# A change to a kernel

A Trainium2 kernel in Tile. Each change is traced through the code before it is run; then its result is given, and at the end why.

## The inputs

From the reference program:

~~~python
D_MODEL = 2048
BATCH = 1
SEQ = 256
DEPTH = 1
MEM_LEN = 256
D_FF = 5632
CONV_CH = 1536
CONV_WIDTH = 31
MLA_HEADS = 12
Q_LORA = 512
KV_LORA = 512
QK_NOPE = 128
QK_ROPE = 64
QK_DIM = QK_NOPE + QK_ROPE
V_HEAD = 128
MEM_HEADS = 4
MEM_HEAD_DIM = 256
N_BRANCH = 3
ROPE_THETA = 10000.0
EPS = 1e-6
Q_BLOCK = 128
IN_SIZES = (2 * CONV_CH, Q_LORA, KV_LORA, QK_ROPE, MEM_HEADS * MEM_HEAD_DIM, N_BRANCH * D_MODEL)
IN_COLS = 2 * CONV_CH + Q_LORA + KV_LORA + QK_ROPE + MEM_HEADS * MEM_HEAD_DIM + N_BRANCH * D_MODEL
kernel_name = "hybrid_gated_conformer_mla_memory_layer"
_first_inputs = setup_inputs
~~~

The reference program's inputs, by name, type and shape:

~~~text
x: float32 [1, 256, 2048]
mem: float32 [1, 256, 2048]
positions: int32 [1, 256]
g_ffn1: float32 [1, 2048]
w_ffn1_gu: float32 [1, 2048, 11264]
w_ffn1_down: float32 [1, 5632, 2048]
g_mix: float32 [1, 2048]
w_in: float32 [1, 2048, 11328]
b_gate: float32 [1, 6144]
conv_w: float32 [1, 31, 1536]
conv_b: float32 [1, 1536]
conv_ln_g: float32 [1, 1536]
conv_ln_b: float32 [1, 1536]
w_conv_out: float32 [1, 1536, 2048]
g_q_a: float32 [1, 512]
w_uq: float32 [1, 512, 2304]
g_kv_a: float32 [1, 512]
w_ukv: float32 [1, 512, 3072]
g_qnorm: float32 [1, 192]
g_knorm: float32 [1, 192]
w_mla_out: float32 [1, 1536, 2048]
g_mem: float32 [1, 2048]
w_mem_kv: float32 [1, 2048, 2048]
g_mqnorm: float32 [1, 256]
g_mknorm: float32 [1, 256]
w_mem_out: float32 [1, 1024, 2048]
w_out: float32 [1, 2048, 2048]
g_ffn2: float32 [1, 2048]
w_ffn2_gu: float32 [1, 2048, 11264]
w_ffn2_down: float32 [1, 5632, 2048]
~~~

## The kernel

This version passes the check below. Parts that the changes do not touch are left out, as marked.

~~~python
import heapq
import math
from contextlib import ExitStack
import numpy as np
import concourse.bass as bass
import concourse.tile as tile
from concourse import mybir
from concourse._compat import with_exitstack
from concourse.masks import make_identity
F32 = mybir.dt.float32
F32R = mybir.dt.float32r
I32 = mybir.dt.int32
# ... lines 13 to 15 left out
P = 128
D = 2048
# ... lines 18 to 20 left out
CONV_W = 31
# ... lines 22 to 25 left out
MEM_HEADS = 4
MEM_HD = 256
# ... lines 28 to 30 left out
CB = 512
NCB = D // CB
# ... lines 33 to 37 left out
IN_MQ = IN_KPE + QK_ROPE
IN_GATE = IN_MQ + MEM_HEADS * MEM_HD
# ... lines 40 to 42 left out
PAIRS = D // (2 * P)
HALF = D_FF // (4 * P)
SEVEN = (0, 2, 4)
N7 = len(SEVEN)
# ... lines 47 to 59 left out
class Layer:
    def __init__(self, ctx, tc, d, out):
# ... lines 62 to 68 left out
        self.mp = pool(name="mp", bufs=4, space=bass.MemoryType.PSUM)
        self.n = 0
        self.slots = self.rings = self.place_of_g = None
        self.pin_dma = True
        self.clock = 0.0
# ... lines 74 to 79 stand in the diff
        order = {t: [i for i, n in enumerate(names) if n == t] for t in dict.fromkeys(names)}
        if self.rings is not None:
            for t, w in (("raw", "raw"), ("h", "wh"), ("l", "wl")):
                last = {i: -1 for i in order[t]}
                for age, j in enumerate(self.rings[w]):
                    if self.where[j] in last:
                        last[self.where[j]] = age
                order[t].sort(key=last.get)
        self.places([n for _, n in FFN_PLACES])
        self.rings, self.place_of_g = order, None
# ... lines 90 to 114 left out
    def slot(self, tag, shape, dt, name=None):
        ring = self.rings[tag]
        i = ring.pop(0)
        ring.append(i)
        return self.at(i, shape, dt, name or tag)
    def gen2(self, at, shape, dt=F32, name="g"):
        return self.at(self.place_of_g[at], shape, dt, name)
    def nm(self, s):
        self.n += 1
        return f"{s}_{self.n}"
    def gen(self, shape, dt=F32, name="g"):
        return self.gp.tile([P] + list(shape), dt, tag="gen", name=self.nm(name))
    def const(self, shape, dt=F32, name="c"):
        n = self.nm(name)
        return self.cst.tile(shape, dt, tag=n, name=n)
    def small(self, shape, name="st"):
        return self.sp.tile([P] + list(shape), F32, tag="small", bufs=24, name=self.nm(name))
    def acc(self):
        return self.accp.tile([P, CB], F32, tag="acc", name=self.nm("acc"))
    def misc(self):
        return self.mp.tile([P, CB], F32, tag="misc", name=self.nm("misc"))
    def junk(self):
        return self.sp.tile([P, CB], F32, tag="junk", bufs=2, name=self.nm("junk"))
    def defer(self, chunks, fn):
        self.n += 1
# ... lines 140 to 147 stand in the diff
    def flush(self):
        self.until(lambda: not self.due)
    def pinned(self, ins, pin=False):
        return self.tc.keep_in_program_order(ins) if pin or self.pin else ins
    def chunk(self, W, k0, kk, c0, N):
        nc = self.nc
        raw = self.slot("raw", [kk, N], F32)
        nc.sync.dma_start(out=raw, in_=W[k0 * P:(k0 + kk) * P, c0:c0 + N].rearrange("(k p) c -> p k c", p=P))
        wh = self.slot("wh", [kk, N], F32R)
        self.pinned(nc.scalar.copy(wh, raw))
# ... lines 158 to 164 stand in the diff
        ahead = list(ahead)
# ... lines 166 to 171 stand in the diff
                st, sp = kt == 0, kt == nk - 1
                for tt in range(2):
                    t = slice(tt * P, tt * P + P)
                    nc.tensor.matmul(ps[tt], xh[:, t], wh[:, j, :], start=st, stop=False)
                    nc.tensor.matmul(ps[tt], xl[:, t], wh[:, j, :], start=False, stop=False)
                    nc.tensor.matmul(ps[tt], xh[:, t], wl[:, j, :], start=False, stop=sp)
            self.tick(kk * N / 1024.0)
        return ps
    def rsqrt_mean(self, ss, n, dim, out=None):
        gp = self.nc.gpsimd
        v = self.small([n], "v")
        gp.tensor_scalar(out=v, in0=ss, scalar1=1.0 / dim, scalar2=EPS, op0=ALU.mult, op1=ALU.add)
        r = self.small([n], "r") if out is None else out
        gp.tensor_tensor(out=r, in0=v, in1=self.mhalf[:, :n], op=ALU.pow)
        return r
    def sumsq(self, acc_ap, src, scale=1.0, pin=False):
# ... lines 188 to 192 left out
        self.pinned(self.nc.scalar.activation(out=j[:, :n], in_=src, func=AF.Square, scale=scale,
                                              accum_out=acc_ap), pin)
    def split_from(self, h, l, src, scale=None):
        nc = self.nc
        if scale is None:
            self.pinned(nc.scalar.copy(h, src))
            self.pinned(nc.vector.tensor_tensor(out=l, in0=src, in1=h.bitcast(F32), op=ALU.subtract))
        else:
            self.pinned(nc.scalar.activation(out=h, in_=src, func=AF.Identity, scale=scale))
            self.pinned(nc.vector.scalar_tensor_tensor(out=l, in0=src, scalar=scale, in1=h.bitcast(F32),
                                                       op0=ALU.mult, op1=ALU.subtract))
    def block_T(self, src, gain, delay=0.0, step=0.0):
        nc = self.nc
        t = {"left": 2}
        def piece(j0):
            if j0 == 0:
                t["h"] = self.gen([4, S], F32R, "tH")
                t["l"] = self.gen([4, S], F32R, "tL")
            h, l = t["h"], t["l"]
# ... lines 212 to 219 stand in the diff
            else:
                for j in range(2):
                    self.split_from(h[:, j0 + j, :], l[:, j0 + j, :], ps[:, j, :], gain(j0 + j))
            t["left"] -= 1
        for i in range(2):
            if delay + i * step > 0:
                self.defer(delay + i * step, lambda i=i: piece(2 * i))
            else:
                piece(2 * i)
        return t
    def xT_fn(self, blocks):
        def get(kt):
            t = blocks[kt // 4]
            self.until(lambda: t["left"] < 2 - kt % 4 // 2)
            return t["h"][:, kt % 4, :], t["l"][:, kt % 4, :]
        return get
    def stats(self, xs, dim, delay, step=1.0, pin=False, t=None):
        t = {} if t is None else t
        ss = self.small([2, len(xs)], "ss")
        def one(c):
            for tt in range(2):
                self.sumsq(ss[:, tt, c:c + 1], xs[c][:, tt], pin=pin)
        def last():
            t["r"] = self.finish_stats(ss, dim)
        for c in range(len(xs)):
            self.defer(delay + step * c, lambda c=c: one(c))
        self.defer(delay + step * len(xs), last)
        return t
    def get(self, t, key="r"):
        self.until(lambda: key in t)
        return t[key]
    def setup(self):
        nc, d = self.nc, self.d
        self.ident = self.const([P, P], name="ident")
# ... lines 254 to 262 stand in the diff
        o, spans = 0, []
        for r in rows:
            n = r.shape[0] // P
            eng.dma_start(out=st[o:o + n, :P], in_=r.rearrange("(n p) -> n p", p=P))
            spans.append((o, n))
            o += n
        return st, total, spans
    def turn_rows(self, st, total, spans, name):
# ... lines 271 to 278 stand in the diff
        self.rows = self.load_rows(
            [d["g_mix"], d["g_ffn2"], d["conv_ln_g"], d["conv_ln_b"], d["conv_b"], d["g_q_a"],
             d["g_kv_a"], d["g_qnorm"][0:P], d["g_knorm"][0:P], d["g_mqnorm"], d["g_mknorm"]], nc.gpsimd)
        self.taps = []
        for b in range(3):
            st = self.gen([CB], F32, "taps")
            nc.gpsimd.dma_start(out=st[:CONV_W, :], in_=d["conv_w"][:, b * CB:(b + 1) * CB])
            self.taps.append(st)
    def setup_mixer(self):
        nc, d = self.nc, self.d
        (self.g_mix, self.g_ffn2, self.ln_g, self.ln_b, self.cv_b, self.g_q_a, self.g_kv_a,
         gqn, gkn, gmq, gmk) = self.turn_rows(*self.rows, "gains")
        self.g_nope = self.const([P, 1], name="g_nope")
# ... lines 292 to 295 left out
        for b in range(3):
            st = self.taps[b]
# ... lines 298 to 312 left out
    def rope_tables(self):
# ... lines 314 to 324 left out
        W = self.gen([16, 2, H2], F32, "rope")
# ... lines 326 to 361 left out
        for nmq in ("g_qnorm", "g_knorm"):
# ... lines 363 to 366 left out
            for half in range(2):
                hs_ = slice(half * H2, (half + 1) * H2)
                ho_ = slice((1 - half) * H2, (2 - half) * H2)
# ... lines 370 to 375 left out
    def pair_chunk(self, W3, pr, cs, seven, step=4):
        nc = self.nc
        ka = slice(2 * pr * P, (2 * pr + 1) * P)
        kb = slice((2 * pr + 1) * P, (2 * pr + 2) * P)
        raw = self.slot("raw", [4, CB], F32)
        def split(src, tags, n, step):
# ... lines 382 to 387 stand in the diff
                                                    op=ALU.subtract))
            return [(h[:, i], l[:, i]) for i in range(n)]
        if not seven:
            for i, k in enumerate((ka, kb)):
                if step == 1:
                    for g in range(2):
                        self.pinned(nc.sync.dma_start(out=raw[:, 2 * i + g], in_=W3[k, g, cs]), self.pin_dma)
                else:
                    self.pinned(nc.sync.dma_start(out=raw[:, 2 * i:2 * i + 2], in_=W3[k, :, cs]), self.pin_dma)
            return split(raw, "hl", 4, step)
        nc.sync.dma_start(out=raw[:, 0:2], in_=W3[ka, :, cs])
        nc.sync.dma_start(out=raw[:, 2], in_=W3[kb, 1, cs])
        nc.sync.dma_start(out=raw[:, 3], in_=W3[kb, 0, cs])
        t = self.slot("t", [3, CB], F32)
        add = lambda o, x, y: nc.vector.tensor_tensor(out=o, in0=x, in1=y, op=ALU.add)
        add(t[:, 0:2], raw[:, 0:2], raw[:, 1:3])
        add(raw[:, 1], t[:, 0], raw[:, 2])
        add(t[:, 2], raw[:, 1], raw[:, 3])
        b11, t2, b22, b21 = split(raw, "hl", 4, 4)
        t1, t3, t4 = split(t, ("th", "tl"), 3, 3)
        return b11, t2, t1, t3, b21, t4, b22
# ... lines 409 to 411 left out
        nc.tensor.matmul(ps, xh, wh, start=st, stop=False)
        nc.tensor.matmul(ps, xl, wh, start=False, stop=False)
        nc.tensor.matmul(ps, xh, wl, start=False, stop=sp)
# ... lines 415 to 430 left out
    def pair_forms(self, xn, pr, g, seven):
        nc = self.nc
        ps = self.misc().rearrange("p (j t) -> p j t", j=4)
        o = 2 * (pr % 2)
        for j, (k, tt) in enumerate(((0, 0), (0, 1), (1, 1), (1, 0))):
            nc.tensor.transpose(ps[:, j], xn[:, tt, (o + k) * P:(o + k + 1) * P], self.ident)
# ... lines 437 to 443 stand in the diff
                    left=[n8 + n7] * 3 + [n8], done7=0, rest=rest)
    def put(self, q, i, x, w, last):
        self.mul(q["F"][i], x, w, i not in q["begun"], last)
        q["begun"].add(i)
# ... lines 448 to 452 left out
        for i, k, g, tt in sorted(todo) if last else todo:
            self.put(q, i, f[k][tt], w[2 * k + g], k == 1 and left[i] == 0)
    def seven(self, q, w, f):
# ... lines 456 to 459 left out
        st = q["done7"] == 0
# ... lines 461 to 466 left out
        if q["done7"] == N7:
# ... lines 468 to 470 left out
            if q["rest"] is not None:
                q["rest"](q["E"])
    def remainders(self, q):
        nc, v = self.nc, self.nc.vector
        p1, q6, p5, p7 = q["Q"]
        q["E"] = e = [self.gen([2, CB], F32, "E") for _ in range(2)]
        nc.scalar.copy(e[0][:, 0], p1)
        v.tensor_tensor(out=e[0][:, 1], in0=q6, in1=e[0][:, 0], op=ALU.subtract)
# ... lines 479 to 490 stand in the diff
                nxt = chunk(n + 1)
            elif end is not None:
                end()
            if seven:
                self.seven(q, w, f)
            else:
                self.eight(q, w, f, last)
            w = nxt
            self.tick(4.0)
            after(q)
    def plain_run(self, W3, cs, blocks, after):
        get = self.xT_fn(blocks)
        def forms(pr):
# ... lines 504 to 510 left out
    def mixed_run(self, W3, cs, forms, after):
        q = self.lazy(lambda: self.quad(PAIRS - N7, N7))
        return [(q, pr, pr in SEVEN, forms.__getitem__, W3, cs, pr == PAIRS - 1,
                 lambda q, pr=pr: after(pr, q)) for pr in range(PAIRS)]
    def prepare(self, forms, xs, c, gain, rstd_):
        rstd = self.get(rstd_)
        for tt in range(2):
            self.nc.scalar.activation(out=xs[c][:, tt], in_=xs[c][:, tt], func=AF.Identity, scale=rstd[:, tt:tt + 1])
        for pr in (2 * c, 2 * c + 1):
            forms[pr] = self.pair_forms(xs[c], pr, gain, pr in SEVEN)
    def lazy(self, make):
        got = []
        def get():
            if not got:
                got.append(make())
            return got[0]
        return get
    def ffn(self, W, forms, W_down, load, done, blocks=None, xs=None, gain=None, rstd_=None, between=None):
# ... lines 529 to 540 left out
        def after(b, pos, q):
# ... lines 542 to 548 left out
            F, E = q["F"], q["E"]
            if E is None:
                rstd = self.get(rstd_)
# ... lines 552 to 570 left out
        units = []
# ... lines 572 to 579 left out
        ys = {}
        def hidden(m):
# ... lines 582 to 584 left out
            pr = half // 2 * HALF + p
# ... lines 586 to 588 left out
        def rest(g):
            def add(E):
                for c in (0, 1):
                    nc.vector.scalar_tensor_tensor(out=ys[2 * g + c], in0=E[c], scalar=0.5, in1=ys[2 * g + c],
                                                   op0=ALU.mult, op1=ALU.add)
# ... lines 594 to 597 left out
        for r, (g, half) in enumerate(runs):
            V = W_down[:, g * 2 * CB:(g + 1) * 2 * CB].rearrange("k (g f) -> k g f", g=2)
# ... lines 600 to 616 left out
                    nc.vector.scalar_tensor_tensor(out=y[:, tt], in0=q["F"][2 * c + tt], scalar=0.5, in1=y[:, tt],
                                                   op0=ALU.mult, op1=ALU.add)
# ... lines 619 to 625 left out
    def gains(self, name, c):
        g = getattr(self, name)
        return lambda j: g[:, 4 * c + j:4 * c + j + 1]
    def run(self):
# ... lines 630 to 633 left out
        self.ffn_stage()
        mem_v = d["mem"].rearrange("(t p) c -> p t c", p=P)
        ms, memT, xs, forms = [], [], [], {}
        rmem, rstd = {}, {}
        self.kvd = [self.dp.tile([P, 2, CB], F32, tag=f"kv{c}", name=f"kv{c}") for c in range(NCB)]
        self.ssk = self.const([P, 2, 2, 2], name="ssmk")
        def load_in(to, v, c):
            x = self.gen([2, CB], F32, "x")
            n = CB // 2 if to is ms and c == 0 else CB
            for o in range(0, CB, n):
                self.pinned(nc.sync.dma_start(out=x[:, :, o:o + n], in_=v[:, :, c * CB + o:c * CB + o + n]), True)
            to.append(x)
        def turn_m(c):
# ... lines 647 to 653 stand in the diff
            if n in (0, 2, 4):
                turn_m(n // 2 + 1)
            if n == 2:
                self.stats(ms, D, 0.1, 2.0, True, rmem)
            if 3 <= n < 3 + NCB:
                load_in(xs, x_v, n - 3)
            if n == 6:
                self.stats(xs, D, 0.1, 2.0, True, rstd)
            if n in (9, 11, 13, 14):
                self.prepare(forms, xs, {9: 0, 11: 1, 13: 2, 14: 3}[n], self.g_ffn1, rstd)
            if pos < PAIRS - 1:
                return
            r = self.get(rmem)
            kv = []
            for c in range(2):
                t = self.gen([2, CB], F32, "mkv")
                kv.append(t)
                for tt in range(2):
                    nc.scalar.activation(out=t[:, tt], in_=q["F"][2 * c + tt], func=AF.Identity,
                                         scale=r[:, tt:tt + 1])
                nc.gpsimd.dma_start(out=self.kvd[2 * g + c], in_=t)
# ... lines 675 to 683 stand in the diff
            units += self.plain_run(W3[:, g], slice(0, CB), memT, lambda pos, q, g=g: mem_unit(g, pos, q))
        xd = [self.dp.tile([P, 2, CB], F32, tag=f"xd{c}", name=f"xd{c}") for c in range(NCB)]
        xd2 = [self.dp.tile([P, 2, CB], F32, tag=f"xe{c}", name=f"xe{c}") for c in range(NCB)]
        xm, bm = [None] * NCB, [None] * NCB
        rmix = {}
        def residual(v):
            def load(c):
                x = self.gen([2, CB], F32, "x")
                nc.gpsimd.dma_start(out=x, in_=v(c))
                return x
            return load
        def done1(c, x):
            nc.gpsimd.dma_start(out=xd[c], in_=x)
            xm[c] = x
            bm[c] = self.block_T(x, self.gains("g_mix", c), *((24.0, 2.0) if c < 2 else (1.0, 1.0)))
            if c == NCB - 1:
                self.stats(xm, D, 2.5, 1.0, t=rmix)
        units += self.ffn(d["w_ffn1_gu"], forms, d["w_ffn1_down"], residual(lambda c: x_v[:, :, c * CB:(c + 1) * CB]),
                          done1, between=(self.load_mixer, self.setup_mixer))
        units += self.mixer_in(bm, xm, rmix)
        ahead = []
        def end1():
# ... lines 706 to 732 stand in the diff
        W = d["w_in"]
        forms = {}
        dram = lambda n: self.dp.tile([P, 2, CB], F32, tag=n, name=n)
        self.mq = []
        self.ssq = self.const([P, 2, 2, 2], name="ssmq")
        self.kpe = self.const([P, 2, QK_ROPE], name="kpe")
        self.sskp = self.const([P, 2, 1], name="sskp")
# ... lines 740 to 746 stand in the diff
        def key_weights():
            raw = self.gen([D // P, QK_ROPE], F32, "kraw")
            nc.gpsimd.dma_start(out=raw, in_=W[:, IN_KPE:IN_KPE + QK_ROPE].rearrange("(k p) c -> p k c", p=P))
            h, l = kw["w"] = [self.gen([D // P, QK_ROPE], F32R, "kw") for _ in range(2)]
            self.split_from(h, l, raw)
        def key(rstd):
            h, l = kw["w"]
            ps = self.misc()[:, :2 * QK_ROPE].rearrange("p (t c) -> p t c", t=2)
            for tt in range(2):
                for kt in range(D // P):
                    x = [a[:, tt * P:tt * P + P] for a in get(kt)]
                    self.mul(ps[:, tt], x, (h[:, kt], l[:, kt]), kt == 0, kt == D // P - 1)
            kpe, krot, H2 = self.kpe, self.krot, QK_ROPE // 2
            for tt in range(2):
                nc.vector.tensor_scalar(out=kpe[:, tt], in0=ps[:, tt], scalar1=rstd[:, tt:tt + 1], scalar2=None,
# ... lines 762 to 767 left out
            nc.vector.tensor_tensor(out=krot, in0=krot, in1=t, op=ALU.add)
        def queries(pos, q):
            if pos == 0:
                key_weights()
            if PAIRS - 5 <= pos < PAIRS - 1:
# ... lines 773 to 779 stand in the diff
                for tt in range(2):
                    nc.scalar.activation(out=m[:, tt], in_=q["F"][2 * c + tt], func=AF.Identity,
                                         scale=rstd[:, tt:tt + 1])
            key(rstd)
            for h in range(MEM_HEADS):
                self.defer(4.0 + 4 * h, lambda h=h: self.head_sumsq(self.ssq, self.mq, h))
        def total(q, c, out):
            for tt in range(2):
                nc.vector.tensor_tensor(out=out[:, tt], in0=q["F"][2 * c + tt], in1=q["E"][c][:, tt], op=ALU.add)
        def latents(pos, q):
            if pos < PAIRS - 1:
# ... lines 791 to 805 left out
        def gate(n, pos, q):
            if pos == PAIRS - 4:
                off = n * 2 * CB
                bias = self.gen([2, CB], F32, "bg")
                nc.gpsimd.dma_start(out=bias, in_=d["b_gate"][off:off + 2 * CB].partition_broadcast(P)
                                    .rearrange("p (c f) -> p c f", c=2))
                for c in range(2):
                    E = q["E"][c]
                    nc.vector.tensor_tensor(out=E, in0=E, in1=bias[:, c:c + 1].to_broadcast([P, 2, CB]), op=ALU.add)
            if pos < PAIRS - 1:
                return
            for c in range(2):
                g = self.gen([2, CB], F32, "gate")
                total(q, c, g)
                nc.scalar.activation(out=g, in_=g, func=AF.Tanh, scale=0.5)
                nc.gpsimd.dma_start(out=self.gd[divmod(2 * n + c, NCB)], in_=g)
        V = lambda c0: W[:, c0:c0 + 2 * CB].rearrange("k (g f) -> k g f", g=2)
        one = slice(0, CB)
        units = self.plain_run(V(IN_MQ), one, blocks, queries)
        units += self.mixed_run(V(IN_CQ), one, forms, latents)
        Wc = W[:, 0:2 * CONV_CH].rearrange("k (g f) -> k g f", g=2)
# ... lines 827 to 836 stand in the diff
        for a in aT:
            nc.gpsimd.memset(a[:, :, 0:PAD], 0.0)
        for b in range(3):
            a = self.gen([2, CB], F32, "ca")
            nc.gpsimd.dma_start(out=a, in_=self.ad[b])
            def piece(j0, a, b):
                ps = self.misc().rearrange("p (j t) -> p j t", j=2)
                for j in range(2):
                    for tt in range(2):
                        nc.tensor.transpose(ps[:, j, tt * P:(tt + 1) * P],
                                            a[:, tt, (j0 + j) * P:(j0 + j + 1) * P], self.ident)
                for j in range(2):
                    ch = 4 * b + j0 + j
                    dst = aT[ch // 3][:, ch % 3, :]
                    nc.scalar.copy(dst[:, PAD:], ps[:, j])
                    nc.scalar.activation(out=ys[ch // 4][:, ch % 4], in_=dst[:, 0:S], func=AF.Identity,
                                         scale=self.cw[:, ch, 0:1], bias=self.cv_b[:, ch:ch + 1])
            for i in range(2):
                self.defer(2.5 + 1.4 * b + 0.7 * i, lambda i=i, a=a, b=b: piece(2 * i, a, b))
        kv = []
        for c in range(NCB):
            t = self.gen([2, CB], F32, "mkv")
            nc.gpsimd.dma_start(out=t, in_=self.kvd[c])
            kv.append(t)
        cqT, ckvT = self.lat
        omT = self.mem_attention(self.mq, kv[:2], kv[2:], self.ssq, self.ssk)
        oT = [None] * 3
        merged = [None] * NCB
        def gate(i, c):
# ... lines 866 to 874 stand in the diff
                nc.vector.scalar_tensor_tensor(out=t, in0=g[:, tt], scalar=1.0, in1=ps[tt],
                                               op0=ALU.add, op1=ALU.mult)
                nc.vector.tensor_tensor(out=merged[c][:, tt], in0=t, in1=merged[c][:, tt], op=ALU.add)
        for c in range(NCB):
            g = gate(2, c)
            ps = self.linear(d["w_mem_out"], c * CB, CB, self.xT_fn(omT), 8)
            m = merged[c] = self.gen([2, CB], F32, "merged")
# ... lines 882 to 897 stand in the diff
        def norm():
            ss = self.small([2], "ssl")
            for tt in range(2):
                self.sumsq(ss[:, tt:tt + 1], c[:, tt])
            self.rsqrt_mean(ss, 2, LORA, rr)
        self.defer(3.0, norm)
# ... lines 904 to 914 stand in the diff
            nc.vector.tensor_tensor(out=t, in0=t, in1=tiles[2], op=ALU.add)
            nc.vector.tensor_tensor(out=t[:, 0:2], in0=t[:, 0:2], in1=t[:, 2:4], op=ALU.add)
            nc.vector.tensor_tensor(out=t[:, 0], in0=t[:, 0], in1=t[:, 1], op=ALU.add)
            ps = self.misc()
            nc.tensor.matmul(ps[:, :S], self.ones, t[:, 0], start=True, stop=True)
            return ps[:, :S]
        m = self.gen2(0, [4, S], F32, "lnm")
        yT = []
        def centre():
            nc.scalar.activation(out=m[:, 0], in_=channel_mean(ys), func=AF.Identity, scale=1.0 / CONV_CH)
            for y in ys:
                nc.vector.tensor_tensor(out=y, in0=y, in1=m[:, 0:1].to_broadcast([P, 4, S]), op=ALU.subtract)
            self.sq = [self.gen2(1 + i, [4, S], F32, "lnq") for i in range(3)]
            for y, q in zip(ys, self.sq):
                nc.scalar.activation(out=q, in_=y, func=AF.Square)
        def scale():
            nc.scalar.activation(out=m[:, 1], in_=channel_mean(self.sq), func=AF.Sqrt, scale=1.0 / CONV_CH,
                                 bias=self.eps)
            nc.vector.reciprocal(m[:, 2], m[:, 1])
        def third(b):
            y = ys[b]
            nc.vector.tensor_tensor(out=y, in0=y, in1=m[:, 2:3].to_broadcast([P, 4, S]), op=ALU.mult)
            for j in range(4):
                ch = 4 * b + j
                nc.scalar.activation(out=y[:, j], in_=y[:, j], func=AF.Silu, scale=self.ln_g[:, ch:ch + 1],
                                     bias=self.ln_b[:, ch:ch + 1])
            h = self.gen2(1 + 2 * b, [4, S], F32R, "yH")
# ... lines 942 to 951 stand in the diff
        for tt in range(2):
            self.sumsq(ss[:, i, tt, hh:hh + 1], tiles[i][:, tt, hh * MEM_HD:(hh + 1) * MEM_HD])
    def mem_attention(self, mq, mk, mv, ssq, ssk):
        nc = self.nc
        sq = self.const([P, 2, 2, 2], name="msq")
        nsq = self.const([P, 2, 2, 2], name="mnsq")
        rk = self.const([P, 2, 2, 2], name="mrk")
        scale = MEM_HD ** -0.5
# ... lines 960 to 962 left out
        nc.gpsimd.tensor_scalar(out=fl(sq), in0=rq, scalar1=scale, scalar2=None, op0=ALU.mult)
        nc.gpsimd.tensor_scalar(out=fl(nsq), in0=rq, scalar1=-scale, scalar2=None, op0=ALU.mult)
# ... lines 965 to 971 left out
        def turn(h, t):
            i, hh = h // 2, h % 2
            qk = t["qk"] = self.gen([2, 2, S], F32, "mqk")
            for w, src in ((0, mq[i]), (1, mk[i])):
# ... lines 976 to 980 left out
                if w == 0:
                    for dc in range(2):
                        nc.scalar.activation(out=qk[:, 0, dc], in_=ps[:, dc], func=AF.Identity,
                                             scale=self.g_mm[:, dc:dc + 1])
                else:
                    nc.vector.tensor_copy(qk[:, 1], ps)
        def scores(h, t):
# ... lines 988 to 1000 left out
            for tt in range(2):
                nc.scalar.activation(out=e[:, 0, tt], in_=sc[:, tt], func=AF.Exp, scale=sq[:, i, tt, hh:hh + 1],
                                     bias=nmx[:, tt:tt + 1], accum_out=sm[:, tt:tt + 1])
# ... lines 1004 to 1033 left out
    def mla_pair(self, pr, cqT, ckvT, krot, sskp, oT, ahead=()):
# ... lines 1035 to 1044 left out
        for tt in range(2):
# ... lines 1046 to 1060 left out
        for tt in range(2):
# ... lines 1062 to 1068 left out
        for tt in range(2):
            for h in range(2):
                self.sumsq(ssk[:, tt, h:h + 1], k4[tt][:, h, 0], scale=rck[:, tt:tt + 1])
        for tt in range(2):
# ... lines 1073 to 1075 left out
        for tt in range(2):
            gp.tensor_scalar(out=rkn[:, tt], in0=rk[:, tt], scalar1=rck[:, tt:tt + 1], scalar2=None, op0=ALU.mult)
        for tt in range(2):
# ... lines 1079 to 1103 left out
        def scores(h):
# ... lines 1105 to 1113 left out
            for tt, (o, n, m) in enumerate(parts):
                v.tensor_tensor_reduce(out=e[:, o:o + n], in0=sc[:, o:o + n], in1=m, op0=ALU.add, op1=ALU.max,
                                       scale=1.0, scalar=-3.0e38, accum_out=mx[:, tt:tt + 1])
# ... lines 1117 to 1119 left out
            for tt, (o, n, m) in enumerate(parts):
                nc.scalar.activation(out=e[:, o:o + n], in_=e[:, o:o + n], func=AF.Exp, scale=sq[:, tt, h:h + 1],
                                     bias=nmx[:, tt:tt + 1], accum_out=sm[:, tt:tt + 1])
# ... lines 1123 to 1156 left out
def kernel(**inputs):
# ... lines 1158 to 1161 left out
    for name in _INS:
        a = np.ascontiguousarray(inputs[name])
        arrays[f"in_{name}_dram"] = a
        args.append(nc.dram_tensor(f"in_{name}_dram", a.shape, mybir.dt.from_np(a.dtype), kind="ExternalInput").ap())
    for i, (shape, dtype) in enumerate(_OUTS):
        dt = mybir.dt.from_np(np.dtype(dtype))
        args.append(nc.dram_tensor(f"out_{i}_dram", shape, dt, kind="ExternalOutput").ap())
# ... lines 1169 to 1172 left out
~~~

## The check

Each version is built for the chip and then run in the instruction-level simulator with its race detector on. The run must end, and the outputs must be finite and agree with the reference within bounds. A version can fail by a data race, a semaphore race, a deadlock, NaN or inf, wrong values, a read of memory that it has not written, or a refusal by the build. The simulator fills memory that was never written with NaN and refuses most reads of bytes that still belong to an earlier tile. Tile gives a tile its slot at its first write; tiles of one tag take their slots in the order in which the code first writes them, while other ready work may be reordered; a deadlock over slots is found when the kernel is built.

## Change 1, to the kernel above

~~~diff
--- before.py
+++ after.py
@@ -74,6 +74,7 @@
         self.due = []
         self.pin = True
         self.begun = 0
+        self.fill, self.fill_rate, self.share = [], 0.0, 0.0
         self.held = False
     def ffn_stage(self):
         names = [t for t, _ in FFN_PLACES]
@@ -140,8 +141,16 @@
         heapq.heappush(self.due, (self.clock + chunks, self.n, fn))
     def tick(self, chunks):
         self.clock += chunks
+        self.share += chunks * self.fill_rate
+        while self.share >= 1.0:
+            self.share -= 1.0
+            if self.fill:
+                self.fill.pop(0)()
         while self.due and self.due[0][0] <= self.clock and not self.held:
             heapq.heappop(self.due)[2]()
+    def drain(self):
+        while self.fill:
+            self.fill.pop(0)()
     def until(self, ready):
         while not ready():
             heapq.heappop(self.due)[2]()
@@ -158,7 +167,7 @@
         wl = self.slot("wl", [kk, N], F32R)
         self.pinned(nc.vector.tensor_tensor(out=wl, in0=raw, in1=wh.bitcast(F32), op=ALU.subtract))
         return wh, wl
-    def linear(self, W, c0, N, xT, nk, ahead=()):
+    def linear(self, W, c0, N, xT, nk, ahead=(), end=None):
         nc = self.nc
         ps = [self.acc()[:, :N] for _ in range(2)]
         step = max(2, 1024 // N)
@@ -166,6 +175,8 @@
         for k0 in range(0, nk, step):
             kk = min(step, nk - k0)
             wh, wl = ahead.pop(0) if ahead else self.chunk(W, k0, kk, c0, N)
+            if end is not None and k0 + kk == nk:
+                end()
             for j in range(kk):
                 kt = k0 + j
                 xh, xl = xT(kt)
@@ -212,8 +223,8 @@
             ps = self.misc().rearrange("p (j t) -> p j t", j=2)
             for j in range(2):
                 for tt in range(2):
-                    nc.tensor.transpose(ps[:, j, tt * P:(tt + 1) * P],
-                                        src[:, tt, (j0 + j) * P:(j0 + j + 1) * P], self.ident)
+                    self.pinned(nc.tensor.transpose(ps[:, j, tt * P:(tt + 1) * P],
+                                                    src[:, tt, (j0 + j) * P:(j0 + j + 1) * P], self.ident))
             g0 = gain(j0)
             if g0 is None or isinstance(g0, float):
                 self.split_from(h[:, j0:j0 + 2, :], l[:, j0:j0 + 2, :], ps, g0)
@@ -254,9 +265,6 @@
         make_identity(nc, self.ident)
         self.mhalf = self.const([P, 16], name="mhalf")
         nc.gpsimd.memset(self.mhalf, -0.5)
-    def load_gains(self, rows, name, eng):
-        st, total, spans = self.load_rows(rows, eng)
-        return self.turn_rows(st, total, spans, name)
     def load_rows(self, rows, eng):
         total = sum(r.shape[0] // P for r in rows)
         st = self.gen([CB], F32, "rows")
@@ -271,8 +279,8 @@
         nc = self.nc
         ps = self.misc()
         self.pinned(nc.tensor.transpose(ps[:, :total], st[:total, :P], self.ident[:total, :total]), name == "gains")
-        cols = self.const([P, total], name=name)
-        nc.scalar.copy(cols, ps[:, :total])
+        cols = self.const([P, total], name=self.nm(name))
+        self.pinned(nc.scalar.copy(cols, ps[:, :total]))
         return [cols[:, a:a + n] for a, n in spans]
     def load_mixer(self):
         nc, d = self.nc, self.d
@@ -382,6 +390,8 @@
             h = self.slot(tags[0], [n, CB], F32R)
             l = self.slot(tags[1], [n, CB], F32R)
             for o in range(0, n, step):
+                if step == 1 and o == 1:
+                    self.opening()
                 r = slice(o, o + step)
                 self.pinned(nc.scalar.copy(h[:, r], src[:, r]))
                 self.pinned(nc.vector.tensor_tensor(out=l[:, r], in0=src[:, r], in1=h[:, r].bitcast(F32),
@@ -437,7 +447,7 @@
         x = self.gen([7, P], F32, "xf")
         for k in range(2):
             nc.scalar.activation(out=x[:, 2 * k:2 * k + 2], in_=ps[:, 2 * k:2 * k + 2], func=AF.Identity,
-                                 scale=g[:, 2 * pr + k:2 * pr + k + 1])
+                                 scale=0.5 if g is None else g[:, 2 * pr + k:2 * pr + k + 1])
         return self.seven_forms(x[:, 0:4], x[:, 4:7]) if seven else self.eight_forms(x[:, 0:4])
     def quad(self, n8, n7, rest=None):
         return dict(F=[self.acc() for _ in range(4)], Q=None, E=None, begun=set(),
@@ -479,12 +489,12 @@
         v.tensor_tensor(out=e[1][:, 0], in0=e[0][:, 1], in1=p5, op=ALU.subtract)
         v.scalar_tensor_tensor(out=e[0][:, 1], in0=e[0][:, 1], scalar=-1.0, in1=p7, op0=ALU.mult, op1=ALU.subtract)
         v.tensor_tensor(out=e[1][:, 1], in0=e[1][:, 0], in1=p7, op=ALU.add)
-    def run_pairs(self, units, end=None):
+    def run_pairs(self, units, end=None, first=None):
         def chunk(n):
             _, pr, seven, _, W3, cs, _, _ = units[n]
             self.begun += 1
             return self.pair_chunk(W3, pr, cs, seven, 1 if self.begun == 1 else 2 if self.begun < 7 else 4)
-        w = chunk(0)
+        w = chunk(0) if first is None else first
         for n, (q, pr, seven, forms, W3, cs, last, after) in enumerate(units):
             q, f = q(), forms(pr)
             if n + 1 < len(units):
@@ -647,7 +657,7 @@
             memT.append(self.block_T(ms[c], lambda j: self.g_mem[:, 4 * c + j:4 * c + j + 1], 0.0, 0.1))
         def mem_unit(g, pos, q):
             n = PAIRS * g + pos
-            self.pin = False
+            self.pin = n < 2
             self.pin_dma = n < 4
             if n < 3:
                 load_in(ms, mem_v, n + 1)
@@ -675,9 +685,19 @@
             if g == 0:
                 for h in range(MEM_HEADS):
                     self.defer(4.0 + 4 * h, lambda h=h: self.head_sumsq(self.ssk, kv, h))
-        self.g_ffn1, self.g_mem = self.load_gains([d["g_ffn1"], d["g_mem"]], "g1", nc.scalar)
+        rows = self.load_rows([d["g_ffn1"], d["g_mem"]], nc.scalar)
         load_in(ms, mem_v, 0)
-        turn_m(0)
+        def opening():
+            idle(20)
+            self.g_ffn1, self.g_mem = self.turn_rows(*rows, "gains")
+            turn_m(0)
+            idle(8)
+        def idle(n):
+            ps = self.misc()
+            for i in range(n):
+                j = i % 4 * P
+                self.pinned(nc.tensor.transpose(ps[:, j:j + P], self.ident, self.ident))
+        self.opening = opening
         W3 = d["w_mem_kv"].rearrange("k (h g f) -> k h g f", h=2, g=2)
         units = []
         for g in range(2):
@@ -706,27 +726,55 @@
             self.mix_stage()
             ahead.extend(self.chunk(d["w_uq"], k0, 2, 0, 2 * QK_DIM) for k0 in (0, 2))
         self.run_pairs(units, end1)
-        merged = self.mixer(ahead)
-        mT = merged
+        opened = []
+        def end2():
+            self.ffn_stage()
+            opened.append(self.pair_chunk(d["w_out"][:, 0:2 * CB].rearrange("k (g f) -> k g f", g=2), 1,
+                                          slice(0, CB), False))
+        forms = {}
+        def form(m, pr):
+            forms[pr] = self.pair_forms(m, pr, None, pr in SEVEN)
+        merged = self.mixer(ahead, xd, form, end2)
         xs, blocks = [], []
         for c in range(NCB):
             x = self.gen([2, CB], F32, "x1")
             nc.gpsimd.dma_start(out=x, in_=xd[c])
             xs.append(x)
-        for c in range(NCB):
-            ps = self.linear(d["w_out"], c * CB, CB, self.xT_fn(mT), D // P)
-            for tt in range(2):
-                nc.vector.tensor_tensor(out=xs[c][:, tt], in0=ps[tt], in1=xs[c][:, tt], op=ALU.add)
-            blocks.append(self.block_T(xs[c], self.gains("g_ffn2", c), 1.0, 1.0))
-        rstd = self.stats(xs, D, 2.5, 1.0)
-        self.ffn_stage()
-        for c in range(NCB):
-            nc.gpsimd.dma_start(out=xd2[c], in_=xs[c])
+        rstd = {}
+        def joined(g, pr, q):
+            if g == 0 and pr == orders[0][0]:
+                for p in (PAIRS - 2, PAIRS - 1):
+                    form(merged[-1], p)
+            if g == 1:
+                forms.pop(pr)
+            if pr == SEVEN[-1]:
+                for c in range(2):
+                    x = xs[2 * g + c]
+                    nc.vector.tensor_tensor(out=x, in0=q["E"][c], in1=x, op=ALU.add)
+            if pr < PAIRS - 1:
+                return
+            for c in (2 * g, 2 * g + 1):
+                x = xs[c]
+                for tt in range(2):
+                    nc.vector.tensor_tensor(out=x[:, tt], in0=q["F"][2 * (c % 2) + tt], in1=x[:, tt], op=ALU.add)
+                nc.gpsimd.dma_start(out=xd2[c], in_=x)
+                blocks.append(self.block_T(x, self.gains("g_ffn2", c), *((24.0, 2.0) if g == 0 else (1.0, 1.0))))
+            if g == 1:
+                self.stats(xs, D, 2.5, 1.0, t=rstd)
+        orders = ((1, 0, 3, 2, 5, 4, 6, 7),) * 2
+        self.flush()
+        units = []
+        for g in range(2):
+            V = d["w_out"][:, g * 2 * CB:(g + 1) * 2 * CB].rearrange("k (g f) -> k g f", g=2)
+            q = self.lazy(lambda: self.quad(PAIRS - N7, N7))
+            units += [(q, pr, pr in SEVEN, forms.__getitem__, V, slice(0, CB), pr == PAIRS - 1,
+                       lambda q, pr=pr, g=g: joined(g, pr, q)) for pr in orders[g]]
         def done2(c, x):
             for tt in range(2):
                 nc.scalar.dma_start(out=out_v[:, tt, c * CB:(c + 1) * CB], in_=x[:, tt])
-        self.run_pairs(self.ffn(d["w_ffn2_gu"], {}, d["w_ffn2_down"], residual(lambda c: xd2[c]), done2,
-                                blocks, xs, self.g_ffn2, rstd))
+        units += self.ffn(d["w_ffn2_gu"], {}, d["w_ffn2_down"], residual(lambda c: xd2[c]), done2,
+                          blocks, xs, self.g_ffn2, rstd)
+        self.run_pairs(units, first=opened[0])
         self.slots.close()
     def mixer_in(self, blocks, xs, rstd_):
         nc, d = self.nc, self.d
@@ -740,7 +788,7 @@
         self.krot = self.const([P, 2, QK_ROPE], name="krot")
         t = self.const([P, 2, QK_ROPE], name="krt")
         self.ad = [dram(f"ad{b}") for b in range(3)]
-        self.gd = {(i, c): dram(f"gd{i}{c}") for i in range(3) for c in range(NCB)}
+        self.gd = {(i, c): dram(f"gd{i}{c}") for i in (1, 2) for c in range(NCB)}
         self.lat = []
         get = self.xT_fn(blocks)
         kw = {}
@@ -773,7 +821,8 @@
                 self.prepare(forms, xs, pos - (PAIRS - 5), self.g_mix, rstd_)
             if pos < PAIRS - 1:
                 return
-            rstd = self.get(rstd_)
+            rstd = self.rmix = self.const([P, 2], name="rmix")
+            nc.vector.tensor_copy(rstd, self.get(rstd_))
             for c in range(2):
                 m = self.gen([2, CB], F32, "mq")
                 self.mq.append(m)
@@ -827,10 +876,10 @@
         for b in range(3):
             units += self.mixed_run(Wc, slice(b * CB, (b + 1) * CB), forms,
                                     lambda pos, q, b=b: conv_in(b, pos, q))
-        for n in range(6):
+        for n in range(2, 6):
             units += self.mixed_run(V(IN_GATE + n * 2 * CB), one, forms, lambda pos, q, n=n: gate(n, pos, q))
         return units
-    def mixer(self, ahead):
+    def mixer(self, ahead, xd, form, end):
         nc, d = self.nc, self.d
         aT = [self.gen2(i, [3, PAD + S], F32, "aT") for i in range(4)]
         ys = [self.gen2(4 + i, [4, S], F32, "y") for i in range(3)]
@@ -866,9 +915,13 @@
             g = self.gen([2, CB], F32, "gate")
             nc.gpsimd.dma_start(out=g, in_=self.gd[i, c])
             return g
+        yT = self.conv(aT, ys)
+        self.fill_rate = 0.0
         for pr in range(HEADS // 2):
+            if pr == 1:
+                self.fill_rate = 2.4
             self.mla_pair(pr, cqT, ckvT, self.krot, self.sskp, oT, ahead if pr == 0 else ())
-        yT = self.conv(aT, ys)
+        self.fill_rate = 0.75
         def add(c, ps, g):
             for tt in range(2):
                 t = self.sp.tile([P, CB], F32, tag="junk", bufs=2, name=self.nm("madd"))
@@ -882,16 +935,37 @@
             for tt in range(2):
                 nc.vector.scalar_tensor_tensor(out=m[:, tt], in0=g[:, tt], scalar=1.0, in1=ps[tt],
                                                op0=ALU.add, op1=ALU.mult)
-        self.flush()
+        self.fill_rate = 0.9
+        blocks = []
+        for c in range(NCB):
+            x = self.gen([2, CB], F32, "xg")
+            nc.gpsimd.dma_start(out=x, in_=xd[c])
+            blocks.append(self.block_T(x, self.gains("g_mix", c), 0.0, 0.1))
+        gates = [self.gate_block(d["w_in"], self.xT_fn(blocks), 0, c) for c in range(NCB)]
+        self.fill_rate = 1.0
         for c in range(NCB):
             g = gate(1, c)
             add(c, self.linear(d["w_mla_out"], c * CB, CB, self.xT_fn(oT), 12), g)
-        mT = []
+        self.drain()
+        self.flush()
         for c in range(NCB):
-            g = gate(0, c)
-            add(c, self.linear(d["w_conv_out"], c * CB, CB, self.xT_fn(yT), 12), g)
-            mT.append(self.block_T(merged[c], lambda j: 0.5, 1.0, 1.0))
-        return mT
+            add(c, self.linear(d["w_conv_out"], c * CB, CB, self.xT_fn(yT), 12, (), end if c == NCB - 1 else None),
+                gates[c])
+            for k in range(2 if c < NCB - 1 else 0):
+                self.defer(1.0 + k, lambda m=merged[c], pr=2 * c + k: form(m, pr))
+        return merged
+    def gate_block(self, W, xT, i, c):
+        nc = self.nc
+        off = i * D + c * CB
+        ps = self.linear(W, IN_GATE + off, CB, xT, D // P)
+        bias = self.slot("bg", [CB], F32)
+        nc.gpsimd.dma_start(out=bias, in_=self.d["b_gate"][off:off + CB].partition_broadcast(P))
+        g = self.gen([2, CB], F32, "gate")
+        for tt in range(2):
+            nc.vector.scalar_tensor_tensor(out=g[:, tt], in0=ps[tt], scalar=self.rmix[:, tt:tt + 1], in1=bias,
+                                           op0=ALU.mult, op1=ALU.add)
+            nc.scalar.activation(out=g[:, tt], in_=g[:, tt], func=AF.Tanh, scale=0.5)
+        return g
     def latent(self, c, gain):
         t = self.block_T(c, lambda j: gain[:, j:j + 1], 1.0, 1.0)
         rr = self.const([P, 2], name="rlat")
@@ -904,11 +978,12 @@
         return t, rr
     def conv(self, aT, ys):
         nc = self.nc
-        for k in range(1, CONV_W):
-            for ch in range(12):
-                y = ys[ch // 4][:, ch % 4]
+        def taps(k, b):
+            for j in range(4):
+                ch, y = 4 * b + j, ys[b][:, j]
                 nc.vector.scalar_tensor_tensor(out=y, in0=aT[ch // 3][:, ch % 3, k:k + S],
                                                scalar=self.cw[:, ch, k:k + 1], in1=y, op0=ALU.mult, op1=ALU.add)
+        self.fill += [lambda k=k, b=b: taps(k, b) for k in range(1, CONV_W) for b in range(3)]
         def channel_mean(tiles):
             t = self.gen([4, S], F32, "lns")
             nc.vector.tensor_tensor(out=t, in0=tiles[0], in1=tiles[1], op=ALU.add)
@@ -942,10 +1017,12 @@
             l = self.gen2(2 + 2 * b, [4, S], F32R, "yL") if b < 2 else self.gen([4, S], F32R, "yL")
             self.split_from(h, l, y)
             yT.append({"h": h, "l": l, "left": 0})
-        self.defer(8.0, centre)
-        self.defer(14.0, scale)
-        for b in range(3):
-            self.defer(17.0 + 3 * b, lambda b=b: third(b))
+        def norm():
+            self.defer(0.5, centre)
+            self.defer(4.0, scale)
+            for b in range(3):
+                self.defer(6.0 + 2 * b, lambda b=b: third(b))
+        self.fill.append(norm)
         return yT
     def head_sumsq(self, ss, tiles, h):
         i, hh = h // 2, h % 2
~~~

### Trace

1. Inventory, in diff order.
 - `__init__`: `fill`, `fill_rate`, `share`. `tick` pops `fill` before `due`; `drain` empties it.
 - `linear`: `end` runs after the last weight chunk is loaded.
 - `block_T`: transposes pinned. `load_gains` removed; `turn_rows` pins its copy and uses unique constant names.
 - `pair_chunk`: `self.opening()` at `step == 1 and o == 1`. `pair_forms`: scale 0.5 when `g is None`. `run_pairs`: `first`.
 - `mem_unit`: `pin = n < 2`. `opening`/`idle`: extra transposes in tag `misc`.
 - `run`: w_out becomes paired units `joined`, followed by ffn2 in the same list; `end2` switches the stage.
 - `mixer_in`: `gd` only for i = 1, 2; `rmix` constant; gate units 2 to 5.
 - `mixer`: conv moved before the attention pairs as fill work; `gate_block` recomputes gate 0; `conv` taps become 90 closures plus `norm`.

2. Opening. Is anything used before it is made? `chunk(0)` has `begun == 1`, so step 1; `split` does piece 0, then at o = 1 calls `opening`, which is assigned before `run_pairs`. It sets `g_ffn1`, `g_mem` and appends memT[0]. Unit 0 then executes `q(), forms(pr)`, after `chunk(0)`. `xT_fn` indexes `blocks[kt // 4]` only when called, so an empty memT at `plain_run` does no harm. No second chunk has step 1, and the `end2` call passes the default 4.

3. `idle`: 20 fp32 transposes of `ident` into offsets 0, 128, 256, 384 of one misc bank: 512 fp32 = 2 KiB, one bank. `ident` is written in `setup`. Nobody reads the bank; all writes are from TensorE, whose matmuls complete in order. The slot frees after the last one, and misc has 4.

4. Names: `cols` is now `self.const(..., name=self.nm(name))`, so two calls with "gains" cannot share a bufs slot.

5. Pinning through n = 1: can pinned order form a cycle? Each newly pinned transpose or copy needs a source written earlier in program order and a misc slot whose readers are earlier too. Nothing printed makes it wait for a later pinned instruction.

6. Gate 0. Units n = 2..5 give `divmod(2n + c, 4)` = (1,0) through (2,3); keys match `gd`, and `gate(i, c)` is now called with 2 and 1 only. `gate_block` takes columns IN_GATE + c*512 and x from `xd`, which `done1` stored before `prepare` scaled xm in place. Formula: ps * rstd + bias, tanh(0.5 *). The old path used the same quantity. `rmix` is copied at the queries' last unit, before mixer. The vector operation has one PSUM input, ps, with SBUF scalar and bias: legal.

7. `self.slot("bg", [CB], F32)` requires a ring named "bg" in the mixer's table. That table (within lines 90 to 114) is left out and the diff does not alter it. Earlier printed uses of "bg" are only a name passed to `gen`. A missing key would stop the build; the printed lines do not decide this.

8. Conv buffers. `m = gen2(0)` is now created before the taps that read aT[0]. Its first write is in `centre`, reached through `norm`, the last fill item, so every tap read is traced before it; the slot is taken at the first write. `sq` at places 1..3 follows the same path. `third`: b=0 uses 1, 2; b=1 uses 3, 4 (ys[0], read by third(0)); b=2 uses 5 (ys[1]). Order is preserved by deferral times 6, 8, 10.

9. Do taps read ys before `piece` writes it? Pieces are due at 2.5, 3.2, 3.9, 4.6, 5.3, 6.0. The rate is 0 for pr = 0 and 2.4 from pr = 1. If the pair's two weight products were its only ticks (w_uq: 2 x 0.75 for N = 384; a 512-wide one over 4 k-tiles: 2 x 1.0), pr = 0 would end at 3.5. The second tick of pr = 1 would then pop taps(1,1) and taps(1,2) at 5.0, before the due loop has run 4.6, 5.3 and 6.0. That would be a read of unwritten ys. But the clock may also move, and `until` may also pop the heap, in mem_attention and mla_pair, whose bodies are mostly left out (965-971, 1004-1033, 1035-1156). The hazard remains open, not shown.

10. End of fill: 30 * 3 = 90 closures plus `norm`. Whatever ticks leave is finished by `drain()`, then `flush()` runs whatever of centre, scale and third 0..2 is still due. So yT has three entries before `self.xT_fn(yT)` is used. With fill empty, the `while self.share >= 1.0` loop merely decrements.

11. Blocks for gate 0: delay 0.0, step 0.1. piece(0) is immediate; the second half is deferred and the tick after kt = 1 runs it. Gen slots: 8 for tH/tL, 4 gates, 4 merged, plus oT. The gp bufs count is left out, so no sum can be formed. A shortage would be a build deadlock.

12. `end2` in the last linear: `k0 + kk == nk` at k0 = 10. `ffn_stage` changes rings before the last chunk's matmuls read wh, wl and yT. Those tiles are released only after all their accessors, which include these matmuls. The new raw/h/l of the pair wait on TensorE, and those matmuls do not wait on the new pair. Later `add` uses `junk` from sp, not a ring.

13. Forms of merged: for c = 0..2, deferred 1.0 and 2.0, fired inside the next linear's 6 ticks, before c = 3's `end2`. Pairs 6, 7 are formed in `joined` after pr = 1. Merged carries 1 + tanh without one half; 0.5 restores it. `o = 2 * (pr % 2)` selects the right half of the 512 columns.

14. Unit order 1,0,3,2,5,4,6,7 with `first` holding pair 1, non-seven: `opened[0]` matches. The forms of 6, 7 use misc before pair 0 opens the seven products. E exists after the third seven, pr = 4 = `SEVEN[-1]`, where `joined` reads it. `last` is pr = 7, and counts 5 + 3 are unchanged. For g = 0 the blocks' first halves are deferred 24.0: six ticks of 4, landing in the unit of pr = 4 after its products. `pop(pr)` happens only in g = 1, after use.

15. ffn2: `blocks` is filled by `joined` by the end of g = 1, before ffn2's first form; stats is deferred and the ticks run it before the first `get` of `rstd`. xd2 is written from x before any in-place scaling, and the DRAM tiles are tracked.

16. Weighing: no fault is certain on the printed lines. The riskiest new access is the taps' read of ys/aT during pair 1 (step 9), followed by gen pressure and the "bg" ring. For the tail of conv, `self.drain()` and `self.flush()` close the use of yT; the early side depends on unseen ticks. The pr = 1 start and the 1,0,3 order fit timings worked out with care, so a pass is forecast with moderate confidence; the likeliest failures are a slot deadlock or a read of unwritten ys.

Verdict before the run: it passes the check (chance of passing: 62 in 100).

### Result

The version read memory that it had not written, or went out of bounds.

~~~text
RuntimeError: Attempt to read data for sbuf tensor aT_1532_9192 (id: 1189) accessed memory that's potentially conflicting with
  - th_1484_8931 (line 115, id: 1165)
~~~

## Trying a fix

Step 9 names this fault, left open there. The reader is a tap on `aT_1532_9192` (id 1189), whose bytes `piece` has not yet taken from `th_1484_8931` (line 115, id 1165). A repair can trace all six pieces, which also write `ys`, before fill starts at `pr == 1`.

~~~diff
--- before.py
+++ after.py
@@ -884,4 +884,5 @@
         aT = [self.gen2(i, [3, PAD + S], F32, "aT") for i in range(4)]
         ys = [self.gen2(4 + i, [4, S], F32, "y") for i in range(3)]
+        turned = []
         for a in aT:
             nc.gpsimd.memset(a[:, :, 0:PAD], 0.0)
@@ -901,4 +902,5 @@
                     nc.scalar.activation(out=ys[ch // 4][:, ch % 4], in_=dst[:, 0:S], func=AF.Identity,
                                          scale=self.cw[:, ch, 0:1], bias=self.cv_b[:, ch:ch + 1])
+                turned.append(j0)
             for i in range(2):
                 self.defer(2.5 + 1.4 * b + 0.7 * i, lambda i=i, a=a, b=b: piece(2 * i, a, b))
@@ -920,4 +922,5 @@
         for pr in range(HEADS // 2):
             if pr == 1:
+                self.until(lambda: len(turned) == 6)
                 self.fill_rate = 2.4
             self.mla_pair(pr, cqT, ckvT, self.krot, self.sskp, oT, ahead if pr == 0 else ())
~~~

Three blocks with two pieces each give six entries, all deferred before the pairs, so `until` ends and every tap is traced after the writes of `aT` and `ys`. Taps still run as fill from pair 1. Deferred work due before the last piece may be drawn forward, still in heap order. The later `w_out` stage has not been reached by the simulator and could hide a second fault. Chance of passing: 77 in 100.

The patched version passed the check.

The pass bears out the open point of step 9: with all six pieces traced first, no tap meets older bytes. It does not show which tap failed; the patched version was not run on a chip. The patch cures the fault. It gives up the pace of whichever pieces are still queued at `pr == 1`, with deferred work ahead of them in the heap. The rule asks for less than all six pieces: `taps(k, b)` reads only channels `4 * b` to `4 * b + 3`, so it needs only the two pieces of its own block `b` traced first. Queueing the taps, with `norm` behind them, from the last piece is another way, which was not run.

## Why change 1 failed

The rule comes from the code and the check: a read traced before its write gets the older bytes. Before the change, `conv` ran after all six pairs, about 21 chunks by an estimate of 3.5 chunks per pair (not run), far past the last piece. A chip would be harmed: taps would use stale data, and the later initial `activation` into `ys` would overwrite their sums.

The trace in hindsight. Step 9 found the place and then left it as "open, not shown", and step 16 forecast a pass because the constants "fit timings worked out with care". That care was assumed.

Printed code was enough to weigh it as the likely failure: no condition links `if pr == 1` to the pieces, and `tick` serves `fill` first. Only extra ticks or heap pops before that tick could have rescued it, and no printed line shows one there.

Step 9 also spoke only of unwritten `ys`; the same tap reads `aT`. There the early memset gives each `aT` tile its first write and so its slot, but it writes only the pad columns.

Step 4 is false in crediting the new name in `turn_rows` with keeping the two sets of gains apart. `const` already passes its name through `nm`, so their tags were unique before the change. This has no part in the failure.

The other suspicions, the "bg" ring in step 7 and a slot shortage in step 11, stand unchanged in the patched version and do not fail there.

To carry over. When work is moved into a queue that is paced by a counter, compare by hand each early pop with the due times of the deferred producers whose data it reads, and look for a condition that links the two. A partial write such as a pad memset does not cover the columns read.
